# A change to a kernel

A Trainium2 kernel in raw Bass. Each change is traced through the code before it is run; then its result is given, and at the end why.

## The inputs

From the reference program:

~~~python
D_MODEL = 2048
BATCH = 1
SEQ = 256
DEPTH = 2
N_EVEN = (DEPTH + 1) // 2
N_ODD = DEPTH // 2
Q_BLOCK = 128
EPS = 1e-6
NEG_INF = -1e30
NSA_HEADS = 8
NSA_KV_HEADS = 2
NSA_GROUP = NSA_HEADS // NSA_KV_HEADS
NSA_HEAD_DIM = 128
CMP_LEN = 32
CMP_STRIDE = 16
CMP_HIDDEN = 256
SLC_LEN = 64
SLC_TOPN = 16
WINDOW = 512
MLA_HEADS = 8
MLA_Q_RANK = 512
MLA_KV_RANK = 512
MLA_NOPE = 128
MLA_ROPE = 64
MLA_V = 128
ROPE_THETA = 10000.0
FOX_HEADS = 16
FOX_HEAD_DIM = D_MODEL // FOX_HEADS
REL_BUCKETS = 32
REL_MAX_DIST = 4096
FFN_HIDDEN = ((8 * D_MODEL + 2) // 3 + 255) // 256 * 256
EVEN_SPLITS = (NSA_HEADS * NSA_HEAD_DIM, 3 * 2 * NSA_KV_HEADS * NSA_HEAD_DIM, 3 * NSA_HEADS,
               MLA_Q_RANK, MLA_KV_RANK, MLA_ROPE)
EVEN_IN = sum(EVEN_SPLITS)
EVEN_MIX = NSA_HEADS * NSA_HEAD_DIM + MLA_HEADS * MLA_V
FOX_SPLITS = (D_MODEL, D_MODEL, D_MODEL, FOX_HEADS, D_MODEL)
FOX_IN = sum(FOX_SPLITS)
kernel_name = 'hybrid_nsa_mla_fox_trunk'
~~~

The reference program's inputs, by name, type and shape:

~~~text
x: float32 [1, 256, 2048]
c: float32 [1, 2048]
positions: int32 [1, 256]
rel_bias: float32 [32, 8]
ada_w: float32 [2, 2048, 12288]
ada_b: float32 [2, 12288]
norm_mix: float32 [2, 2048]
norm_ffn: float32 [2, 2048]
ffn_w1: float32 [2, 2048, 5632]
ffn_w3: float32 [2, 2048, 5632]
ffn_w2: float32 [2, 5632, 2048]
even_w_in: float32 [1, 2048, 3672]
even_w_out: float32 [1, 2048, 2048]
nsa_gate_b: float32 [1, 24]
nsa_cmp_pos_k: float32 [1, 32, 128]
nsa_cmp_w1_k: float32 [1, 4096, 256]
nsa_cmp_w2_k: float32 [1, 256, 128]
nsa_cmp_pos_v: float32 [1, 32, 128]
nsa_cmp_w1_v: float32 [1, 4096, 256]
nsa_cmp_w2_v: float32 [1, 256, 128]
mla_q_norm: float32 [1, 512]
mla_w_uq: float32 [1, 512, 1536]
mla_kv_norm: float32 [1, 512]
mla_w_ukv: float32 [1, 512, 2048]
fox_w_in: float32 [1, 2048, 8208]
fox_w_out: float32 [1, 2048, 2048]
fox_f_b: float32 [1, 16]
fox_q_norm: float32 [1, 128]
fox_k_norm: float32 [1, 128]
final_norm: float32 [2048]
~~~

## The kernel

This version passes the check below. Parts that the changes do not touch are left out, as marked.

~~~python
from contextlib import ExitStack
import numpy as np
import concourse.bass as bass
import concourse.mybir as mybir
F32, F32R, BF16, I32 = mybir.dt.float32, mybir.dt.float32r, mybir.dt.bfloat16, mybir.dt.int32
ALU, ACT, AX = mybir.AluOpType, mybir.ActivationFunctionType, mybir.AxisListType
P, T, D, FF = 128, 256, 2048, 5632
KT = D // P
EPS, NEG = 1e-6, -1e30
RING = 4
SH1, SC1, G1, SH2, SC2, G2 = range(6)
GATES = ((0, G1), (0, G2), (1, G1), (1, G2))
GATE_OF = {"out0": 0, "down00": 1, "down01": 1, "down02": 1, "out1": 2, "down10": 3, "down11": 3, "down12": 3}
N_CMP, CMP_LEN, CMP_STRIDE = 15, 32, 16
NSA_SCALE, MLA_SCALE, FOX_SCALE = 128 ** -0.5, 192 ** -0.5, 128 ** -0.5
ADA_ORDER = [((layer, seg), kt) for layer, seg, a, b in (
    (0, G1, 0, 16), (0, SC2, 0, 16), (0, SH2, 0, 16), (0, G2, 0, 16),
    (1, SH1, 0, 8), (1, SC1, 0, 16), (1, SH1, 8, 16), (1, SC2, 0, 16), (1, G1, 0, 16), (1, SH2, 0, 16), (1, G2, 0, 16))
    for kt in range(a, b)]
ADA_DONE = {vec: n + 1 for n, (vec, kt) in enumerate(ADA_ORDER) if kt == KT - 1}
ADA_APART = (1, SH1)
ADA_BEFORE = dict(zip([v for v in ADA_DONE if v != ADA_APART][1:], [v for v in ADA_DONE if v != ADA_APART]))
BUCKET_FROM = [1, 2, 3, 4, 5, 6, 7, 8, 9, 10, 11, 12, 13, 14, 15, 16, 23, 32, 46, 64, 91, 128, 182, 256,
               363, 512, 725, 1024, 1449, 2048, 2897]
# ... lines 25 to 30 stand in the diff
S_PSG, S_PI, S_ALL = 256, 320, 322
def constants():
    c = np.zeros((P, C_ALL), np.float32)
    i = np.arange(P)
    c[:, C_ID:C_ID + P] = np.eye(P)
    c[:, C_UT:C_UT + P] = i[:, None] <= i[None, :]
    c[:, C_ONE:C_ONE + P] = 1.0
    c[:, C_NEG:C_NEG + P] = np.where(i[None, :] > i[:, None], NEG, 0.0)
    c[:, C_THR] = np.tile(np.array([NEG] + BUCKET_FROM, np.float32), 4)
    c[:, C_INV:C_INV + 32] = np.float32(10000.0) ** (-np.arange(32, dtype=np.float32) / np.float32(32))
    end = np.arange(N_CMP) * CMP_STRIDE + CMP_LEN - 1
    for tb in range(2):
        seen = end[None, :] <= (i + P * tb)[:, None]
        c[:, C_CM + 15 * tb:C_CM + 15 * tb + 15] = seen
        c[:, C_CN + 15 * tb:C_CN + 15 * tb + 15] = np.where(seen, 0.0, NEG)
# ... lines 46 to 59 left out
def spread_positions(pos):
    s = np.zeros((P, S_ALL), np.int32)
    s[:, 0:T] = pos[0]
    s[:, S_PSG:S_PI] = np.repeat(pos[0].reshape(64, 4).T, 32, axis=0)
    s[:, S_PI:] = pos[0].reshape(2, P).T
    return s
def tiled(w, starts, n, per=4):
    a = w.reshape(-1, per, P, w.shape[-1])
    return np.ascontiguousarray(np.stack([a[..., s:s + n].transpose(0, 2, 1, 3).reshape(-1, P, per * n) for s in starts]))
def laid_out(a):
    even, fox = a["even_w_in"][0], a["fox_w_in"][0]
    gates = np.concatenate([even[:, 2560:2584], even[:, 3608:3672]], axis=1)
# ... lines 72 to 86 stand in the diff
        self.src, self.nk, self.cols, self.kt0, self.vec, self.kt = src, nk, cols, kt0, vec, kt
        if kind == "a":
            self.vec, self.kt = ADA_ORDER[n]
class Chunk:
    def __init__(self, name, i, units, buf, before):
        self.name, self.i, self.units, self.buf, self.before = name, i, units, buf, before
        self.w = [u for u in units if u.kind == "w"]
# ... lines 94 to 97 left out
    def tick(self, ins, key, by=1):
        ins.then_inc(self.sem, by)
        self.value += by
        self.noted[key] = self.value
# ... lines 102 to 106 left out
class Plan:
# ... lines 108 to 111 left out
    def unit(self, kind, **kw):
        u = Unit(kind, self.s, {"w": self.w, "a": self.a, "r": self.r}[kind], self.w, self.a, self.r, **kw)
        self.s += 1
        self.w += kind == "w"
        self.a += kind == "a"
        self.r += kind == "r"
        self.kinds.append(kind)
        return u
    def chunk(self, name, i, weights, ada=0, buf=None, early=()):
        units, done = [], 0
        for j, (src, nk, cols, kt0) in enumerate(weights):
            units.append(early[j] if j < len(early) else self.unit("w", src=src, nk=nk, cols=cols, kt0=kt0))
            while done < ada * (j + 1) // len(weights):
                units.append(self.unit("a"))
                done += 1
        buf = i % 2 if buf is None else buf
        c = Chunk(name, i, units, buf, self.last[buf])
        self.last[buf] = c.key
        return c
class Up:
    def __init__(self, plan, layer, part, first, n, ada):
        self.vec = ADA_ORDER[plan.a][0] if ada else None
        assert not ada or ADA_ORDER[plan.a][1] == 0
        self.layer, self.first, self.n, self.ada = layer, first, n, ada
# ... lines 136 to 138 left out
        self.s0, self.w0, self.a0, self.before = plan.s, plan.w, plan.a, list(plan.last)
# ... lines 140 to 152 left out
        plan.last = [self.key + ("gate",), self.key + ("up",), None]
    def at(self, kind, j):
        return self.pattern.index((kind, j))
class Machine:
    def __init__(self, nc, t, ctx, known):
        self.nc, self.known, self.signals = nc, known, {}
        self.ctx = ctx
        def sb(name, shape, dt=F32):
            return ctx.enter_context(nc.sbuf_tensor(name, shape, dt))
        def overlay(*groups):
            size, made = 0, []
            for group in groups:
                with ExitStack() as one:
                    made.append([one.enter_context(nc.sbuf_tensor(n, s, d)) for n, s, d in group])
                size = max(size, sum(4 * int(np.prod(s[1:])) for _, s, _ in group))
            sb("room_" + groups[0][0][0], [P, size // 4])
            return made
        self.X = sb("X", [P, 2, D])
        self.ACC = sb("ACC", [P, D])
        self.RAW = sb("RAW", [P, RING, 2048])
        self.WHI = sb("WHI", [P, 2, 2048], F32R)
        (self.WLO,), (_, self.BF) = overlay(
            [("WLO", [P, 2, 2048], F32R)],
            [("BF_ROOM", [P, 2048], F32), ("BF", [P, 2, 32, 32], F32)])
        ((self.AHI, self.ALO), (_, self.XG), (self.O, self.KN, self.RP, self.KRO, self.HCT, self.KCT, self.VCN)) = overlay(
            [("AHI", [P, KT, T], F32R), ("ALO", [P, KT, T], F32R)],
            [("XG_ROOM", [P, KT, T], F32), ("XG", [P, KT, T], F32)],
            [("O", [P, 16, T], F32), ("KN", [P, 8, T], F32), ("RP", [P, 2, 8, 64], F32), ("KRO", [P, 2, P], F32),
             ("HCT", [P, 2, 2, 30], F32), ("KCT", [P, 32], F32), ("VCN", [P, 2, P], F32)])
        (self.GHI, self.GLO), (self.PRO,), (self.XT, self.CQH, self.CQL), (_, self.QN), (self.KT_F, self.V_F) = overlay(
            [("GHI", [P, KT, T], F32R), ("GLO", [P, KT, T], F32R)],
            [("PRO", [P, RING, 2048], F32)],
# ... lines 185 to 187 left out
        (self.BIAS, self.NV), (self.MV, self.QRK), (self.QT_F,), (self.WSH, self.WSL), (self.ACC2,) = overlay(
# ... lines 189 to 192 left out
            [("ACC2", [P, D], F32)])
        self.GROW = sb("GROW", [P, D])
# ... lines 195 to 199 left out
        (self.L, self.PT), (_, self.WTL) = overlay(
            [("L", [P, 2, 2, 384], F32), ("PT", [P, 2, 2, 384], F32)],
            [("WTL_ROOM", [P, 1024], F32), ("WTL", [P, 2048], F32R)])
        self.WTH = self.AHI[:, 8:16, :].rearrange("p k t -> p (k t)")
        self.CON = sb("CON", [P, C_ALL])
# ... lines 205 to 207 left out
        self.VC = sb("VC", [P, V_ALL])
        self.COND = sb("COND", [P, KT])
        self.GS = sb("GS", [P, 4, KT])
        self.SHM = sb("SHM", [P, 4, KT])
        self.MD = sb("MD", [P, KT])
# ... lines 213 to 232 left out
        self.ROWS = self.L[:, 1].rearrange("p a b -> p (a b)")[:, 0:512]
# ... lines 234 to 239 left out
        self.CZ = G[:, 1280:1280 + 34 * KT].rearrange("p (k z) -> p k z", z=34)
# ... lines 241 to 248 left out
        self.PS = ctx.enter_context(nc.psum_tensor("PS", [P, 8, 512], F32))
        self.ID, self.UT, self.ONE = (self.CON[:, c:c + P] for c in (C_ID, C_UT, C_ONE))
        self.pro_full = [ctx.enter_context(nc.semaphore(f"pro_full{i}")) for i in range(RING)]
        self.raw_full = [ctx.enter_context(nc.semaphore(f"raw_full{i}")) for i in range(RING)]
# ... lines 253 to 268 left out
    def acc(self, buf):
        return self.PS[:, 2 * buf:2 * buf + 2, :]
# ... lines 271 to 278 left out
    def adder(self, vec):
        return self.ACC2 if vec == ADA_APART else self.ACC
    def make_plan(self, t):
# ... lines 282 to 305 stand in the diff
            for src, nk, cols, kt0 in rows(t["cmp_in"][i], 256, per=8):
                self.cmp_in[i].append(plan.unit("r", src=src, nk=nk, cols=cols, kt0=kt0))
                self.nsa_ada.append(plan.unit("a"))
        self.mla_in = ([plan.chunk("mla", i, rows(t["mla_q"][i], 384), 1, buf=(i + 1) % 2) for i in range(4)]
                       + [plan.chunk("mla", 4 + i, rows(t["mla_kv"][i], 512), (2, 2, 1, 1)[i], buf=(i + 1) % 2) for i in range(4)])
        early, self.out_ada, self.out_order = [[], []], [], []
        for n, count in enumerate((1, 1, 1, 2, 1, 2, 1, 1)):
            src, nk, cols, kt0 = rows(t["even_out"][n % 2], 512)[n // 2]
            early[n % 2].append(plan.unit("w", src=src, nk=nk, cols=cols, kt0=kt0))
            self.out_ada.append([plan.unit("a") for _ in range(count)])
            self.out_order += [early[n % 2][-1]] + self.out_ada[-1]
        self.even_out = [plan.chunk("out0", i, rows(t["even_out"][i], 512), (0, 0, 4, 0)[i], early=early[i] if i < 2 else ()) for i in range(4)]
        def ffn(layer, ada_up, ada_down):
            parts = []
            for k, (first, n) in enumerate(((0, 4), (4, 4), (8, 3))):
# ... lines 321 to 329 left out
        self.fox_kind = [("q", 0), ("k", 0), ("f", 0), ("v", 0)] + [(kind, part) for part in (1, 2, 3) for kind in "qkv"]
        self.fox_at = {kp: s for s, kp in enumerate(self.fox_kind)}
        first = [[], []]
        for g in range(4):
            for s in range(2):
                src, nk, cols, kt0 = rows(t["fox_in"][4 * s], 512)[g]
                first[s].append(plan.unit("w", src=src, nk=nk, cols=cols, kt0=kt0))
        self.fox_in = []
        for s, (kind, part) in enumerate(self.fox_kind):
            weights = [(t["fox_f"], KT, 16, 0)] if kind == "f" else rows(t["fox_in"][4 * "qkv".index(kind) + part], 512)
            self.fox_in.append(plan.chunk("fox", s, weights, 1, buf=2 if kind == "f" else s % 2 if s < 2 else (s + 1) % 2, early=first[s] if s < 2 else ()))
        self.fox_first = sorted(self.fox_in[0].w + self.fox_in[1].w, key=lambda u: u.s)
        self.fox_g = [plan.chunk("fox_g", i, rows(t["fox_in"][12 + i], 512), (3, 2, 3, 2)[i], buf=i % 2) for i in range(4)]
        self.fox_out = [plan.chunk("out1", i, rows(t["fox_out"][i], 512), (3, 3, 3, 0)[i], buf=i % 2) for i in range(4)]
# ... lines 344 to 350 stand in the diff
                          ("out0", 3): (0, SH2), ("out1", 3): (1, SH2)}
        self.in_rows = {k: v for k, v in self.finish_at.items() if v[1] not in (G1, G2)}
        self.ahead = {1: self.ffns[0][0][0].first_units, 2: self.fox_first[:2], 3: self.ffns[1][0][0].first_units}
        self.first_unit = {units[0].n for units in self.ahead.values()}
        self.apart_free = {self.ahead[1][0].n: ("o_ready", 11), self.ahead[2][0].n: ("ada_sum", ((1, SH1), 3)),
# ... lines 356 to 360 left out
        self.norm_of = {"out0": 1, "down02": 2, "out1": 3, "down12": "final"}
        order = [("even_in", i) for i in range(7)]
        order += [("eo", 7)]
        for layer in range(2):
            order += [("norm", 2 * layer + 1, g) for g in range(4)]
            for k in range(3):
                order += [("up", layer, k), ("up", layer, k, "last")]
            if layer == 0:
# ... lines 369 to 374 stand in the diff
        name, i = key[0], key[1]
        if name == "even_in":
            return ("st_copied", key) if i < 3 else ("nv_ready", key) if i < 5 else ("st_ready", key) if i < 7 else ("gk_kept", key)
# ... lines 378 to 402 left out
    def w_view(self, tile, u):
# ... lines 404 to 407 left out
        return tile[:, (u.s if tile is self.RAW else u.n + (u.n in self.swapped)) % (RING if tile is self.RAW else 2), 0:u.nk * u.cols]
def flat(tile):
    return tile.rearrange("p a b -> p (a b)")
def sync_program(block, nc, t, out, m):
    @block.sync
    def _(sp):
        kinds = m.plan.kinds
        def load(u):
            if u.s >= RING:
                if kinds[u.s - RING] == "r":
                    sp.wait_ge(m["row_used"].sem, u.r_before - sum(k == "r" for k in kinds[u.s - RING + 1:u.s]))
                elif kinds[u.s - RING] == "w":
                    sp.wait_ge(m["lo_ready"].sem, u.w_before - sum(k == "w" for k in kinds[u.s - RING + 1:u.s]))
                else:
                    sp.wait_ge(m["ada_used"].sem, u.a_before - sum(k == "a" for k in kinds[u.s - RING + 1:u.s]))
# ... lines 423 to 431 stand in the diff
        def load_chunks(chunks):
            for c in chunks:
                for u in c.units:
                    load(u)
        def load_up(up):
            w1, w3 = t["ffn_1"][up.layer], t["ffn_3"][up.layer]
            layer, seg = up.vec or (0, 0)
            def turn(i, first):
                for j, (kind, n) in enumerate(up.pattern):
                    held, k = up.pattern[j - RING]
                    ago = j < RING
                    if first and ago:
                        sp.wait_ge(m["lo_ready"].sem, up.w0 - (RING - 1 - j))
                    elif held == "w":
                        sp.wait_ge(m["lo_ready"].sem, i * 8 + (up.w0 + k + 1 - 8 * ago))
                    else:
                        sp.wait_ge(m["ada_used"].sem, i * 4 + (up.a0 + k + 1 - 4 * ago))
                    slot = (up.s0 + j) % RING
                    if kind == "a":
                        at = slice(P * n, P * n + P) if first else bass.ds(i * (4 * P) + P * n, P)
                        sp.dma_start(m.RAW[:, slot, :], t["ada_w"][layer][at, D * seg:D * seg + D]).then_inc(m.raw_full[slot], 16)
                    else:
                        at = slice(P * up.first, P * up.first + P) if first else bass.ds(i * P + P * up.first, P)
                        of = m.first_turn[n] if first and up.peel else n
                        sp.dma_start(m.RAW[:, slot, :], (w1 if of < 4 else w3)[of % 4][at, :]).then_inc(m.raw_full[slot], 16)
            turn(0, True)
# ... lines 458 to 467 stand in the diff
        for n, u in enumerate(m.prologue):
            if isinstance(u, tuple):
# ... lines 470 to 472 left out
        load_chunks(m.even_in[3:])
        cmp_units = m.cmp_in[0] + m.cmp_in[1]
        for n, (u, a) in enumerate(zip(cmp_units, m.nsa_ada)):
            load(u)
            load(a)
            if n == 1:
                wait("ss_ready", ("even_in", 6))
                for i, name in enumerate(("nsa_cmp_w2_k", "nsa_cmp_w2_v")):
                    m["w2c_full"].tick(sp.dma_start(m.W2C[:, i], t[name][0].rearrange("(k p) n -> p k n", p=P)), "all", 16)
# ... lines 482 to 485 left out
        for up, down in m.ffns[0]:
# ... lines 487 to 492 left out
        for up, down in m.ffns[1]:
            load_up(up)
            load_chunks(down)
        for tb in range(2):
            for half, name in enumerate(("result", "result_act")):
                cols = slice(1024 * half, 1024 * half + 1024)
                sp.wait_ge(m[name].sem, m[name].at(tb))
                m["stored"].tick(sp.dma_start(out[0, P * tb:P * tb + P, cols], m.X[:, tb, cols]), "all", 16)
        sp.wait_ge(m["stored"].sem, m["stored"].at("all"))
def gpsimd_program(block, nc, t, out, m):
    @block.gpsimd
# ... lines 504 to 510 stand in the diff
                row = t["ada_b"][layer:layer + 1, D * seg + 512 * q:D * seg + 512 * q + 512]
                m["grow_bias"].tick(pool.dma_start(m.GSUM[32 * q:32 * q + 32, :], row.to_broadcast([32, 512])), k, 16)
# ... lines 513 to 517 left out
            m["gate_full"].tick(pool.dma_start(m.GROW[:], row.to_broadcast([P, D])), k, 16)
            wait("gate_full", k)
        pool.wait_ge(m["ada_sum"].sem, m["ada_sum"].at(((1, G2), 3)))
        m["gain_full"].tick(pool.dma_start(m.ACC[:], t["final_norm"].rearrange("(a n) -> a n", a=1).to_broadcast([P, D])), 0, 16)
        pool.wait_ge(m["gain_full"].sem, m["gain_full"].at(0))
def scalar_program(block, nc, t, out, m):
    @block.scalar
    def _(act):
        A = nc.scalar.activation
        def wait(name, key):
            act.wait_ge(m[name].sem, m[name].at(key))
        prepared = set()
        def hi(u):
            if u.s in prepared:
                return
            prepared.add(u.s)
            act.wait_ge(m.raw_full[u.s % RING], 16 * (u.s // RING + 1))
            if u.n in m.apart_free:
                wait(*m.apart_free[u.n])
            elif u.n >= 2 and u.n not in m.beside_ring:
                act.wait_ge(m["w_used"].sem, m.buffer_used(u))
            A(m.w_view(m.WHI, u), m.w_view(m.RAW, u), ACT.Copy).then_inc(m["hi_ready"].sem, 1)
# ... lines 540 to 590 left out
        def keep_x(n, i):
# ... lines 592 to 595 left out
            wait("gs_ready", n)
            for j in range(4):
                kt = 4 * i + j
                src = m.PS[:, 6:8, P * j:P * j + P] if i == 3 else m.tps(i % 2)[:, j, :].rearrange("p (b t) -> p b t", b=2)
                m["xg_kept"].tick(A(m.XG[:, kt, :].rearrange("p (b t) -> p b t", b=2), src, ACT.Copy, scale=m.GS[:, n, kt:kt + 1]), ("norm", n, i))
        def rows_summed(c, n, tb):
            wait("y_added", m.rows_key(c, tb))
# ... lines 603 to 607 left out
        def highs(n, g, tb=None):
# ... lines 609 to 612 left out
            for j in range(4):
                kt = 4 * g + j
# ... lines 615 to 629 left out
        m["con_full"].tick(act.dma_start(m.CON[:], t["const_table"][:, :]), 0, 16)
# ... lines 631 to 634 left out
        m["silu_done"].tick(A(m.COND[:], m.VC[:, V_C:V_C + KT], ACT.Silu), "cond")
        wait("x_full", "all")
        for i in range(4):
# ... lines 638 to 658 stand in the diff
                m["gates_ready"].tick(A(m.GATES[:], m.GATES[:], ACT.Sigmoid), 0)
                return
            chunk_done(c)
            if c.i < 5:
                wait(*(("bias_sum", 5) if c.i < 2 else ("t_done", ("even_in", 0 if c.i == 2 else c.i - 1))))
                m["st_copied"].tick(A(m.S2[:] if c.i == 1 else m.ST[:], m.acc(c.buf), ACT.Copy), c.key)
                if c.i >= 3:
                    m["nv_ready"].tick(A(m.NV[:, c.i - 3], m.acc(c.buf)[:, :, 256:512], ACT.Copy), c.key)
            else:
                squares(c.key, lambda tb: m.acc(c.buf)[:, tb, :], lambda tb: m.S2[:, tb, :])
# ... lines 669 to 700 left out
        wait("t_done", ("even_in", 6))
# ... lines 702 to 732 left out
        c0, c1, c2, c3 = (c.w for c in m.even_out)
# ... lines 734 to 789 left out
        def out_between(c, j):
            n = m.norm_of[c.key[0]]
            if c.i and j == 1:
                wait("y_added", (c.key[0], c.i - 1))
# ... lines 794 to 797 left out
        wait("y_added", ("out0", 0))
# ... lines 799 to 801 left out
        def ffn(parts, key, then, come, norm_in):
            for k, (up, down) in enumerate(parts):
# ... lines 804 to 807 left out
                def hi_at(i, j, apart=False):
                    s = up.at("w", j) if j < 8 else per
                    act.wait_ge(m.raw_full[(up.s0 + s) % RING], i * (16 * per // RING) + 16 * ((up.s0 + s) // RING + 1))
                    act.wait_ge(m["w_used"].sem, up.w0 if apart else i * 8 + (up.w0 + j - 1))
                    A(m.WHI[:, (up.w0 + j) % 2, :], m.RAW[:, (up.s0 + s) % RING, :], ACT.Copy).then_inc(m["hi_ready"].sem, 1)
                silu.loop(up.key + ("base",), up.n)
                def hidden(i, first):
# ... lines 815 to 831 left out
                    A(m.GHI[:, bass.ds(i * 4, 4), :], m.tps(0), ACT.Copy).then_inc(hs.sem, 1)
# ... lines 833 to 850 left out
                for c in down:
# ... lines 852 to 854 left out
                    if up.n == 3 and c.i:
                        wait("y_added", down[c.i - 1].key)
# ... lines 857 to 869 left out
        def fox_first(c):
# ... lines 871 to 878 left out
            kind, part = m.fox_kind[c.i]
# ... lines 880 to 937 left out
def tensor_program(block, nc, t, out, m):
    @block.tensor
    def _(pe):
        mm, turn = nc.tensor.matmul, nc.tensor.transpose
        def wait(name, key):
            pe.wait_ge(m[name].sem, m[name].at(key))
        def product(u_n, nk, cols, stat, dst, first, last, rows=(0, 1), between=None, at=2, apart=False):
            if apart:
                whi, wlo = (w.rearrange("p (k n) -> p k n", n=cols) for w in (m.WTH, m.WTL[:]))
            else:
                whi, wlo = (w[:, u_n % 2, 0:nk * cols].rearrange("p (k n) -> p k n", n=cols) for w in (m.WHI, m.WLO))
# ... lines 949 to 962 left out
        def turned_product(u, stat, dst, first, last):
            whi, wlo = (w[:, u.n % 2, 0:u.nk * u.cols].rearrange("p (k n) -> p k n", n=u.cols) for w in (m.WHI, m.WLO))
# ... lines 965 to 970 left out
        def unit(c, j, stat, ready, rows=(0, 1)):
            u = c.w[j]
            if j == 0 and c.before:
                wait(*m.freed_by(c.before))
            if ready:
                wait(*ready)
            pe.wait_ge(m["lo_ready"].sem, u.n + 1)
            if c.key in (("even_in", 7), ("fox", m.fox_at["f", 0])):
                turned_product(u, stat, m.acc(c.buf)[0:u.cols, 0, 0:T], j == 0, j == len(c.w) - 1).then_inc(m["w_used"].sem, 1)
                return
            ins = product(u.n, u.nk, u.cols, stat, lambda tb: m.acc(c.buf)[0:P if len(rows) == 2 else 30, tb, 0:u.cols],
                          j == 0, j == len(c.w) - 1, rows)
            ins.then_inc(m["w_used"].sem, 1)
# ... lines 984 to 1023 left out
        def x_turn(n, i):
            wait("y_added", ([k for k in m.norm_of if m.norm_of[k] == n][0], i))
# ... lines 1026 to 1033 left out
        def rows_turn(c, n, tb):
            wait("y_added", m.rows_key(c, tb))
# ... lines 1036 to 1048 left out
        def last_two(c, stat, ready):
            n, count = m.norm_of[c.key[0]], len(c.w)
# ... lines 1051 to 1065 left out
        def first_unit(c, n, u_n, dst, beside=None):
            whi, wlo = (w[:].rearrange("p (k n) -> p k n", n=512) for w in (m.WSH, m.WSL))
            for tb in range(2):
                for k in range(4):
                    wait("lo_split", ("norm", n, 0, tb, k))
                    xh, xl = (a[:, k, P * tb:P * tb + P] for a in (m.AHI, m.ALO))
                    mm(dst(tb), xh, whi[:, k, :], start=k == 0, stop=False)
                    mm(dst(tb), xh, wlo[:, k, :], start=False, stop=False)
                    ins = mm(dst(tb), xl, whi[:, k, :], start=False, stop=False)
                if tb == 0:
                    rows_turn(c, n, 1)
                    if n == 2:
                        finish((1, SC2), range(0, 8))
                        spread(n, 1)
                        finish((1, SC2), range(8, KT))
# ... lines 1081 to 1089 stand in the diff
            for k in ks:
                kt = u.kt0 + k
                wait("lo_split", ("norm", 0, kt))
                for tb in range(2):
                    xh, xl = (a[:, kt, P * tb:P * tb + P] for a in (m.AHI, m.ALO))
                    dst = m.acc(c.buf)[:, tb, :]
# ... lines 1096 to 1102 stand in the diff
                if c.key in m.finish_at:
                    if c.i == 3:
                        wait("xg_kept", ("norm", m.norm_of[c.key[0]], 1))
                    (vector_rows if c.key in m.in_rows else finish)(m.finish_at[c.key])
                out = c.key[0] in m.norm_of
                for j, u in enumerate(c.w):
# ... lines 1109 to 1114 left out
                    unit(c, j, stat(c, u), ready(c, j), rows)
                    if out and c.i and j == 0:
                        x_turn(m.norm_of[c.key[0]], c.i - 1)
                    if j == min(1, len(c.w) - 1) and i:
                        after(chunks[i - 1])
                    between(c, j)
# ... lines 1121 to 1127 stand in the diff
            for i in range(16):
                for a in range(3):
                    ins = mm(m.PS[:, 7, 32 * i:32 * i + 32], m.OH[q % 2][:, i, :], m.TBL[:, a].rearrange("p g h -> p (g h)"),
                             start=a == 0, stop=a == 2)
            m["bias_sum"].tick(ins, q)
# ... lines 1133 to 1141 left out
                    ins = turn(m.x_turned(g)[:, j, P * tb:P * tb + P], m.X[:, tb, at:at + P], m.ID)
            m["t_done"].tick(ins, ("norm", 0, g))
        def spread_both():
# ... lines 1145 to 1170 stand in the diff
        wait("cond_spaced", 0)
        mod_rows(0, 0)
        bias_piece(1)
        x_raw(0)
        x_raw(1)
        mod_rows(0, 1)
        spread_both()
# ... lines 1178 to 1204 stand in the diff
        def even_between(c, j):
            if c.i == 3 and j < 3:
                even_after(m.even_in[j])
        run(m.even_in[3:], lambda c, u: halves(m.AHI, m.ALO, u.kt0), lambda c, j: None, even_after, between=even_between)
        def cmp_unit(n):
            i, u = n // 4, m.cmp_in[n // 4][n % 4]
            pe.wait_ge(m.raw_full[u.s % RING], 16 * (u.s // RING + 1))
            for k in range(u.nk):
                g = 32 * (k % 4)
                ins = mm(m.PS[g:g + 32, 0, 256 * i:256 * i + 256], m.BF[:, i, u.kt0 + k, :], m.RAW[:, u.s % RING, 256 * k:256 * k + 256],
                         start=u.kt0 + k < 4, stop=u.kt0 + k >= 28)
# ... lines 1216 to 1261 left out
        wait(*m.freed_by(("even_in", 6)))
        scores(0)
        finish((0, G1))
        wait("gk_kept", ("even_in", 7))
        wait("tf_ready", ("even_in", 6))
# ... lines 1267 to 1271 left out
        wait("gates_in", ("even_in", 7))
# ... lines 1273 to 1380 left out
        def out_unit(i, j, half, within=lambda: None):
# ... lines 1382 to 1386 left out
            whi, wlo = (w[:, u.n % 2, :].rearrange("p (k n) -> p k n", n=512) for w in (m.WHI, m.WLO))
# ... lines 1388 to 1442 left out
        def ffn(parts, come, n_norm):
            for k, (up, down) in enumerate(parts):
# ... lines 1445 to 1451 left out
                def hidden(i, first):
                    for j in range(8):
                        buf, g = divmod(m.first_turn[j] if first else j, 4)
# ... lines 1455 to 1579 left out
        def fox_opening():
            q, k, f = m.fox_in[:3]
            for j, u in enumerate(m.fox_first):
# ... lines 1583 to 1593 left out
                product(u.n, 4, 512, halves(m.AHI, m.ALO, u.kt0), lambda tb: m.acc(c.buf)[:, tb, :], g == 0, g == 3).then_inc(m["w_used"].sem, 1)
# ... lines 1595 to 1599 left out
def vector_program(block, nc, t, out, m):
    @block.vector
    def _(dve):
        V = nc.vector
        TS, TT, STT = V.tensor_scalar, V.tensor_tensor, V.scalar_tensor_tensor
        def wait(name, key):
            dve.wait_ge(m[name].sem, m[name].at(key))
# ... lines 1607 to 1611 left out
        def lo(u):
            if u.s in prepared:
                return
            prepared.add(u.s)
            dve.wait_ge(m["hi_ready"].sem, u.n + 1)
            if u.n >= 2 and u.n not in m.apart_free and u.n not in m.beside_ring:
                dve.wait_ge(m["w_used"].sem, m.buffer_used(u))
            TT(m.w_view(m.WLO, u), m.w_view(m.RAW, u), m.w_view(m.WHI, u).bitcast(F32), ALU.subtract).then_inc(m["lo_ready"].sem, 1)
        def ada(u):
            v, kt, acc = u.vec, u.kt, m.adder(u.vec)
            dve.wait_ge(m.raw_full[u.s % RING], 16 * (u.s // RING + 1))
# ... lines 1623 to 1627 left out
            else:
                dve.wait_ge(m["ada_used"].sem, u.n)
                STT(out=acc[:], in0=raw, scalar=m.COND[:, kt:kt + 1], in1=acc[:], op0=ALU.mult, op1=ALU.add).then_inc(m["ada_used"].sem, 1)
        def finish(v):
            layer, seg = v
# ... lines 1633 to 1640 left out
        def modulate(layer, seg, n, total):
            bias = m.VC[:, V_ADA + 96 * layer + KT * seg:V_ADA + 96 * layer + KT * seg + KT]
# ... lines 1643 to 1647 left out
            else:
# ... lines 1649 to 1652 left out
                dve.wait_ge(m["gs_ready"].sem, m["gs_ready"].value)
# ... lines 1654 to 1710 left out
        for a, (src, rest) in enumerate(((m.DL, m.DL2), (m.DL2, m.DL3), (m.DL3, None))):
# ... lines 1712 to 1725 left out
        def angles():
# ... lines 1727 to 1731 left out
            for part in (6.28125, 0.0019350051879882812, 3.0199159819567e-07):
                link(STT(out=m.ANG[:, 0:2, :], in0=m.ANG[:, 2:4, :], scalar=-part, in1=m.ANG[:, 0:2, :], op0=ALU.mult, op1=ALU.add))
            link(TS(m.ANG[:, 0:2, :], m.ANG[:, 0:2, :], float(np.float32(3.1415925)), float(np.float32(-3.1415925)), ALU.min, ALU.max))
            link(STT(out=m.ANG[:, 2:4, :], in0=m.ANG[:, 0:2, :], scalar=-1.0, in1=m.ANG[:, 0:2, :], op0=ALU.mult, op1=ALU.min))
            m["ang_ready"].tick(TS(m.ANG[:, 2:4, :], m.ANG[:, 2:4, :], np.pi / 2, None, ALU.add), 0)
        def steps(q):
            tb, i0 = (0, 16 * q) if q < 2 else (1, 16 * (q - 2))
            if q >= 2:
                wait("bias_sum", q - 2)
            token = m.POST[:, P * tb:P * tb + P].unsqueeze(1).to_broadcast([P, 16, P])
            edge = m.PSG[:, i0:i0 + 16].unsqueeze(2).to_broadcast([P, 16, P])
            m["oh_ready"].tick(TT(m.OH[q % 2], token, edge, ALU.is_ge), q)
        def modulated(kt):
            if kt >= 4:
                wait("lo_split", ("norm", 0, kt - 4))
# ... lines 1747 to 1763 stand in the diff
        def rooted(g):
            wait("t_done", ("norm", 0, g))
            m["xg_ready"].tick(TT(m.XG[:, 4 * g:4 * g + 4, :], m.x_turned(g), m.RSP.unsqueeze(1).to_broadcast([P, 4, T]), ALU.mult), g)
        def keep_bias(q):
            tb, s0 = (0, 64 * q) if q < 2 else (1, 64 * (q - 2))
            wait("bias_sum", q)
            dst = m.BIAS[:, :, P * tb + s0:P * tb + s0 + 64].rearrange("p h s -> p s h")
            m["bias_kept"].tick(V.tensor_copy(dst, m.PS[:, 7, :].rearrange("p (s h) -> p s h", h=8)), q)
        steps(0)
        spaced()
        steps(1)
        keep_bias(0)
        steps(2)
        inverse_root(("norm", 0), 2, D)
        for tb in range(2):
            ins = TS(m.DG[:, tb, :], m.ID, m.RS[:, 3, tb:tb + 1], None, ALU.mult)
        m["diag_ready"].tick(ins, 0)
        keep_bias(1)
        wait("spread_done", 0)
# ... lines 1783 to 1809 stand in the diff
                m["gk_kept"].tick(V.tensor_copy(m.GK, m.acc(c.buf)[0:88, 0, 0:T]), c.key)
            elif c.i >= 5:
                inverse_root(c.key, 2, 512)
                wait("t_done", m.before_batch[c.key])
                for tb in range(2):
                    m["st_ready"].tick(TS(m.ST[:, tb, :], m.acc(c.buf)[:, tb, :], m.RS[:, 3, tb:tb + 1], None, ALU.mult), c.key)
        def bias_masked():
            dve.wait_ge(m["bias_kept"].sem, m["bias_kept"].value)
            after = m.CON[:, C_NEG:C_NEG + P].unsqueeze(1).to_broadcast([P, 8, P])
# ... lines 1819 to 1821 left out
        def blocks():
            link(V.memset(m.BF[:, :, :, 30:32], 0.0))
# ... lines 1824 to 1945 left out
        link(STT(out=lc, in0=m.PS[:, 4, 0:240], scalar=NSA_SCALE, in1=bc, op0=ALU.mult, op1=ALU.add))
# ... lines 1947 to 1984 left out
        c0, c1, c2, c3 = (c.w for c in m.even_out)
# ... lines 1986 to 2036 left out
        def residual(c):
            chunk_done(c)
            if c.key == ("out0", 1):
                wait("y_added", ("out0", 0))
# ... lines 2041 to 2086 left out
        def lows(n, g, tb=None):
            cols = slice(0, T) if tb is None else slice(P * tb, P * tb + P)
            for j in range(4):
                kt = 4 * g + j
# ... lines 2091 to 2119 left out
        def ffn(parts, then, come, norm_in):
            for k, (up, down) in enumerate(parts):
# ... lines 2122 to 2125 left out
                def clear(up):
                    if up.ada:
                        wait("ada_sum", (ADA_BEFORE[up.vec], 3))
                        link(V.memset(m.ACC[:], 0.0))
                per = len(up.pattern)
                def lo_at(i, s, j, apart=False):
                    dve.wait_ge(m["hi_ready"].sem, i * 8 + (up.w0 + j + 1))
                    dve.wait_ge(m["w_used"].sem, up.w0 if apart else i * 8 + (up.w0 + j - 1))
                    TT(m.WLO[:, (up.w0 + j) % 2, :], m.RAW[:, (up.s0 + s) % RING, :], m.WHI[:, (up.w0 + j) % 2, :].bitcast(F32), ALU.subtract).then_inc(m["lo_ready"].sem, 1)
                def hidden(i, first):
                    for s, (kind, j) in list(enumerate(up.pattern))[1:] + [(per, ("w", 8))]:
                        slot, full = (up.s0 + s) % RING, 16 * ((up.s0 + s) // RING + 1)
                        if kind == "a":
                            if first and j == 0:
                                clear(up)
                            dve.wait_ge(m.raw_full[slot], i * (16 * per // RING) + full)
# ... lines 2142 to 2217 left out
        def fox_first(c):
# ... lines 2219 to 2228 left out
            kind, part = m.fox_kind[c.i]
# ... lines 2230 to 2248 left out
        def fox_second(c):
            if c.key[0] == "fox_g":
                split_lo(c.key, m.GLO[:, 4 * c.i:4 * c.i + 4, :], m.tps(1), m.GHI[:, 4 * c.i:4 * c.i + 4, :])
            elif c.key[0] == "fox" and m.fox_kind[c.i][0] in "qk":
                kind, part = m.fox_kind[c.i]
# ... lines 2254 to 2332 left out
    for _ in range(2):
# ... lines 2334 to 2337 left out
~~~

## The check

Each version is built for the chip and then run in the instruction-level simulator with its race detector on. The run must end, and the outputs must be finite and agree with the reference within bounds. A version can fail by a data race, a semaphore race, a deadlock, NaN or inf, wrong values, a read of memory that it has not written, or a refusal by the build. The simulator fills memory that was never written with NaN and refuses most reads of bytes that still belong to an earlier tile.

## Change 1, to the kernel above

~~~diff
--- before.py
+++ after.py
@@ -25,6 +25,10 @@
 C_ID, C_UT, C_ONE, C_NEG, C_THR, C_INV, C_CM, C_CN = 0, 128, 256, 384, 512, 513, 545, 575
 C_BLK, C_LEAD, C_STACK, C_GROUP = 605, 609, 611, 643
 C_ALL = 647
+GROUPS = ((0, 3), (3, 4), (7, 4), (11, 3), (14, 2))
+LAST = len(GROUPS) - 1
+def row_tiles(n):
+    return 8 if n == 2 else 4
 V_C, V_MIX, V_FFN, V_QN, V_KVN, V_FQ, V_FK, V_PK = 0, 16, 48, 80, 84, 88, 89, 90
 V_PV, V_ADA, V_RB, V_RBS, V_GB, V_FB = 122, 154, 346, 354, 362, 386
 V_ALL = 387
@@ -72,15 +76,18 @@
     wide, quads = range(0, D, 512), range(0, FF, 512)
     def up(w):
         return np.stack([tiled(w[layer], quads, 512).transpose(1, 0, 2, 3).reshape(4, -1, 2048) for layer in range(2)])
+    opening = {}
+    for g, (at, n) in enumerate(GROUPS):
+        opening[f"ada_open{g}"] = np.stack([tiled(a["ada_w"][0], [D * seg + P * at], P * n, row_tiles(n))[0] for seg in (SH1, SC1)])
+        opening[f"even_open{g}"] = tiled(even[P * at:P * at + P * n], range(0, 1536, 512), 512, n)[:, 0]
     return {
-        "even_in": tiled(even, [512 * i + 24 * (i > 4) for i in range(7)], 512), "even_gates": tiled(gates, [0], 88, KT)[0, 0],
+        **opening, "even_in": tiled(even, [512 * i + 24 * (i > 4) for i in range(3, 7)], 512), "even_gates": tiled(gates, [0], 88, KT)[0, 0],
         "even_out": tiled(a["even_w_out"][0], wide, 512),
         "cmp_in": np.stack([tiled(a["nsa_cmp_w1_" + n][0], [0], 256, 8)[0] for n in "kv"]),
         "mla_q": tiled(a["mla_w_uq"][0], range(0, 1536, 384), 384), "mla_kv": tiled(a["mla_w_ukv"][0], range(0, 2048, 512), 512),
         "fox_in": tiled(fox, [*range(0, 3 * D, 512), *range(3 * D + 16, 4 * D + 16, 512)], 512), "fox_f": tiled(fox, [3 * D], 16, KT)[0, 0],
         "fox_out": tiled(a["fox_w_out"][0], wide, 512),
-        "ffn_1": up(a["ffn_w1"]), "ffn_3": up(a["ffn_w3"]), "ffn_2": np.stack([tiled(a["ffn_w2"][layer], wide, 512) for layer in range(2)]),
-        "ada_open": np.stack([tiled(a["ada_w"][0], range(D * seg, D * seg + D, 512), 512) for seg in (SH1, SC1)])}
+        "ffn_1": up(a["ffn_w1"]), "ffn_3": up(a["ffn_w3"]), "ffn_2": np.stack([tiled(a["ffn_w2"][layer], wide, 512) for layer in range(2)])}
 class Unit:
     def __init__(self, kind, s, n, w_before, a_before, r_before, src=None, nk=0, cols=0, kt0=0, vec=None, kt=0):
         self.kind, self.s, self.n, self.w_before, self.a_before, self.r_before = kind, s, n, w_before, a_before, r_before
@@ -282,24 +289,27 @@
         plan = self.plan = Plan()
         def rows(w, n, per=4):
             return [(w[k], per, n, per * k) for k in range(w.shape[0])]
-        self.prologue, self.scales = [], []
+        self.prologue, self.scales = [], [[] for _ in GROUPS]
         opening = [[], [], []]
         def scale_unit(g, i):
-            self.scales.append(plan.unit("r", vec=(0, SC1), kt=4 * i, kt0=512 * g))
-            self.prologue += [self.scales[-1], ("shift", g, i)]
+            n = GROUPS[g][1]
+            nk = row_tiles(n)
+            self.scales[g].append(plan.unit("r", src=t[f"ada_open{g}"][SC1, i], nk=nk, cols=P * n, kt=nk * i))
+            self.prologue += [self.scales[g][-1], ("shift", g, i)]
         def weight_unit(c, g):
-            src, nk, cols, kt0 = rows(t["even_in"][c], 512)[g]
-            opening[c].append(plan.unit("w", src=src, nk=nk, cols=cols, kt0=kt0))
+            at, n = GROUPS[g]
+            opening[c].append(plan.unit("w", src=t[f"even_open{g}"][c], nk=n, cols=512, kt0=at))
             self.prologue.append(opening[c][-1])
-        for g in range(4):
-            for i in range(3):
+        for g, (_, n) in enumerate(GROUPS):
+            count = KT // row_tiles(n)
+            for i in range(count - 1):
                 scale_unit(g, i)
             weight_unit(0, g)
-            scale_unit(g, 3)
+            scale_unit(g, count - 1)
             weight_unit(1, g)
             weight_unit(2, g)
-        self.even_in = [plan.chunk("even_in", i, rows(t["even_in"][i], 512), buf=i, early=opening[i]) for i in range(3)]
-        self.even_in += [plan.chunk("even_in", i, rows(t["even_in"][i], 512), 4, buf=(i + 1) % 2) for i in range(3, 7)]
+        self.even_in = [plan.chunk("even_in", i, [(u.src, u.nk, u.cols, u.kt0) for u in opening[i]], buf=i, early=opening[i]) for i in range(3)]
+        self.even_in += [plan.chunk("even_in", i, rows(t["even_in"][i - 3], 512), 4, buf=(i + 1) % 2) for i in range(3, 7)]
         self.even_in.append(plan.chunk("even_in", 7, [(t["even_gates"], KT, 88, 0)], buf=0))
         self.cmp_in, self.nsa_ada = [[], []], []
         for i in range(2):
@@ -344,7 +354,7 @@
         during = {("fox", 4): 0, ("fox", 5): 1, ("fox", 7): 2, ("fox", 8): 3, ("fox", 10): 4, ("fox", 11): 5, ("fox_g", 0): 6, ("fox_g", 1): 7}
         self.pair_in = {key: 12 + p for key, p in during.items()}
         self.ffns.append(ffn(1, (True, False, False), (none, none, none)))
-        assert plan.a == len(ADA_ORDER) and plan.r == KT + 8
+        assert plan.a == len(ADA_ORDER) and plan.r == sum(len(s) for s in self.scales) + 8
         self.pairs = [(n, h) for n in ("sel", "win", "mla") for h in (0, 2, 4, 6)] + [("fox", h) for h in range(0, 16, 2)]
         self.first_turn = [0, 4, 1, 5, 2, 6, 3, 7]
         self.finish_at = {("down00", 0): (0, G2), ("down01", 0): (1, SC1), ("down02", 0): (1, SH1), ("fox_g", 1): (1, G1), ("down10", 0): (1, G2),
@@ -369,6 +379,8 @@
                 order += [("norm", 2, g) for g in range(4)] + [("fox", s) for s, (kind, _) in enumerate(self.fox_kind) if kind in "qk"]
                 order += [("fox_g", i) for i in range(4)]
         self.before_batch = dict(zip(order[1:], order[:-1]))
+    def shift_at(self, g, i):
+        return sum(len(s) for s in self.scales[:g]) + i
     def buffer_used(self, u):
         return u.n - (3 if u.n - 1 in self.first_unit else 2 if u.n - 2 in self.first_unit or u.n in self.swapped else 1)
     def freed_by(self, key):
@@ -423,9 +435,6 @@
             slot, full = u.s % RING, m.raw_full[u.s % RING]
             if u.src is None:
                 (layer, seg), kt = u.vec, u.kt
-                if u.kind == "r":
-                    sp.dma_start(m.RAW[:, slot, :], t["ada_open"][seg, u.kt0 // 512, kt // 4]).then_inc(full, 16)
-                    return
                 sp.dma_start(m.RAW[:, slot, :], t["ada_w"][layer][P * kt:P * kt + P, D * seg:D * seg + D]).then_inc(full, 16)
                 return
             sp.dma_start(m.w_view(m.RAW, u), u.src).then_inc(full, 16)
@@ -458,10 +467,10 @@
             with sp.Fori(1, up.n) as i:
                 turn(i, False)
         def load_shift(g, i):
-            n = 4 * g + i
+            n, u = m.shift_at(g, i), m.scales[g][i]
             if n >= RING:
                 wait("shift_used", n - RING)
-            sp.dma_start(m.PRO[:, n % RING, :], t["ada_open"][SH1, g, i]).then_inc(m.pro_full[n % RING], 16)
+            sp.dma_start(m.PRO[:, n % RING, 0:u.nk * u.cols], t[f"ada_open{g}"][SH1, i]).then_inc(m.pro_full[n % RING], 16)
         def wait(name, key):
             sp.wait_ge(m[name].sem, m[name].at(key))
         m["vec_full"].tick(sp.dma_start(m.VC[:], t["vectors"][:, :]), 0, 16)
@@ -504,7 +513,7 @@
     def _(pool):
         def wait(name, key):
             pool.wait_ge(m[name].sem, m[name].at(key))
-        last_use = [("columns", 3), ("y_added", ("out0", 3)), ("y_added", ("down02", 3)), ("y_added", ("out1", 3))]
+        last_use = [("columns", LAST), ("y_added", ("out0", 3)), ("y_added", ("down02", 3)), ("y_added", ("out1", 3))]
         for k, (layer, seg) in enumerate(GATES):
             wait(*last_use[k])
             for q in range(4):
@@ -638,21 +647,23 @@
             x_squares(("norm", 0), i)
         root(("norm", 0), 2)
         def row_kept(g):
-            wait("shift_used", 4 * g + 3)
-            m["row_kept"].tick(A(m.ROWS, m.PS[:, 6, :], ACT.Copy), g)
+            n = P * GROUPS[g][1]
+            wait("shift_used", m.shift_at(g, len(m.scales[g]) - 1))
+            m["row_kept"].tick(A(m.ROWS[:, 0:n], m.PS[:, 6, 0:n], ACT.Copy), g)
         def opened(g):
             wait("gs_ready", ("open", g))
-            for kt in range(4 * g, 4 * g + 4):
+            at, n = GROUPS[g]
+            for kt in range(at, at + n):
                 m["hi_split"].tick(A(m.AHI[:, kt, :], m.XG[:, kt, :], ACT.Identity, scale=m.GS[:, 0, kt:kt + 1], bias=m.SHM[:, 0, kt:kt + 1]), ("norm", 0, kt))
         c0, c1, c2 = m.even_in[:3]
-        for g in range(4):
+        for g in range(LAST + 1):
             if g:
                 hi(c2.w[g - 1])
             hi(c0.w[g])
             row_kept(g)
             opened(g)
             hi(c1.w[g])
-        hi(c2.w[3])
+        hi(c2.w[LAST])
         def even_first(c):
             if c.i == 7:
                 wait("gates_in", c.key)
@@ -1081,9 +1092,10 @@
                     else:
                         beside(0)
             ins.then_inc(m["w_used"].sem, 1)
-        def opening_unit(c, j, ks=range(4)):
+        def opening_unit(c, j, ks=None):
             u = c.w[j]
-            whi, wlo = (w[:, u.n % 2, :].rearrange("p (k n) -> p k n", n=512) for w in (m.WHI, m.WLO))
+            ks = range(u.nk) if ks is None else ks
+            whi, wlo = (w[:, u.n % 2, 0:512 * u.nk].rearrange("p (k n) -> p k n", n=512) for w in (m.WHI, m.WLO))
             if j == 0 and c.i == 0:
                 wait("xg_ready", 3)
             pe.wait_ge(m["lo_ready"].sem, u.n + 1)
@@ -1096,7 +1108,7 @@
                     mm(dst, xh, whi[:, k, :], start=kt == 0, stop=False)
                     mm(dst, xh, wlo[:, k, :], start=False, stop=False)
                     ins = mm(dst, xl, whi[:, k, :], start=False, stop=kt == KT - 1)
-            if 3 in ks:
+            if u.nk - 1 in ks:
                 ins.then_inc(m["w_used"].sem, 1)
         def run(chunks, stat, ready, after=lambda c: None, rows=(0, 1), between=lambda c, j: None):
             for i, c in enumerate(chunks):
@@ -1121,7 +1133,7 @@
             after(chunks[-1])
         def bias_piece(q):
             wait("oh_ready", q)
-            if q == 4:
+            if q == 3:
                 wait("columns_read", 0)
             elif q:
                 wait("bias_kept", q - 1)
@@ -1145,26 +1157,27 @@
             wait("diag_ready", 0)
             m["spread_done"].tick(mm(m.PS[:, 5, 0:T], m.ONE, m.DGF, start=True, stop=True), 0)
         def cond_rows(k, src, odd, start, stop):
-            return mm(m.PS[32 * (k % 4):32 * (k % 4) + 32, 6, :], m.CZ[:, k, odd:odd + 32], src, start=start, stop=stop)
+            return mm(m.PS[32 * (k % 4):32 * (k % 4) + 32, 6, 0:src.shape[-1]], m.CZ[:, k, odd:odd + 32], src, start=start, stop=stop)
         def mod_rows(g, i):
-            u, n = m.scales[4 * g + i], 4 * g + i
+            u, n = m.scales[g][i], m.shift_at(g, i)
             pe.wait_ge(m.raw_full[u.s % RING], 16 * (u.s // RING + 1))
             if g and i == 0:
                 wait("row_kept", g - 1)
-            for k in range(4):
-                ins = cond_rows(u.kt + k, m.RAW[:, u.s % RING, 512 * k:512 * k + 512], 0, i == 0, False)
+            for k in range(u.nk):
+                ins = cond_rows(u.kt + k, m.RAW[:, u.s % RING, u.cols * k:u.cols * k + u.cols], 0, u.kt + k < 4, False)
             m["row_used"].tick(ins, ("ada", u.n))
             pe.wait_ge(m.pro_full[n % RING], 16 * (n // RING + 1))
-            for k in range(4):
-                ins = cond_rows(4 * i + k, m.PRO[:, n % RING, 512 * k:512 * k + 512], 1, False, i == 3)
+            for k in range(u.nk):
+                ins = cond_rows(u.kt + k, m.PRO[:, n % RING, u.cols * k:u.cols * k + u.cols], 1, False, u.kt + k >= KT - 4)
             m["shift_used"].tick(ins, n)
         def columns(g):
             wait("row_kept", g)
             if g < 2:
-                wait("bias_kept", (3, 5)[g])
+                wait("bias_kept", (2, 5)[g])
             both = m.PS[:, 7, 0:2 * KT].rearrange("p (s k) -> p s k", k=KT)
-            for j in range(4):
-                ins = mm(both[:, :, 4 * g + j], m.ROWS[:, P * j:P * j + P], m.CON[:, C_LEAD:C_LEAD + 2], start=True, stop=True)
+            at, n = GROUPS[g]
+            for j in range(n):
+                ins = mm(both[:, :, at + j], m.ROWS[:, P * j:P * j + P], m.CON[:, C_LEAD:C_LEAD + 2], start=True, stop=True)
             m["columns"].tick(ins, g)
         c0, c1, c2 = m.even_in[:3]
         bias_piece(0)
@@ -1178,27 +1191,38 @@
         bias_piece(2)
         mod_rows(0, 2)
         x_raw(2)
-        bias_piece(3)
         x_raw(3)
         mod_rows(0, 3)
         columns(0)
-        for g in range(1, 4):
+        for g in range(1, LAST):
+            four = GROUPS[g - 1][1] == 4
             opening_unit(c0, g - 1)
             mod_rows(g, 0)
             if g == 1:
-                bias_piece(4)
+                bias_piece(3)
             opening_unit(c1, g - 1, (0, 1))
             mod_rows(g, 1)
             if g == 1:
+                bias_piece(4)
+            opening_unit(c1, g - 1, (2, 3) if four else (2,))
+            mod_rows(g, 2)
+            if g == 1:
                 bias_piece(5)
-            opening_unit(c1, g - 1, (2, 3))
-            mod_rows(g, 2)
-            opening_unit(c2, g - 1, (0, 1))
+            if four:
+                opening_unit(c2, g - 1, (0,))
             mod_rows(g, 3)
+            opening_unit(c2, g - 1, (1,) if four else (0,))
             columns(g)
-            opening_unit(c2, g - 1, (2, 3))
+            opening_unit(c2, g - 1, (2, 3) if four else (1, 2))
+        opening_unit(c0, LAST - 1)
+        mod_rows(LAST, 0)
+        opening_unit(c1, LAST - 1)
+        mod_rows(LAST, 1)
+        opening_unit(c2, LAST - 1, (0,))
+        columns(LAST)
+        opening_unit(c2, LAST - 1, (1, 2))
         for c in (c0, c1, c2):
-            opening_unit(c, 3)
+            opening_unit(c, LAST)
         def even_after(c):
             if c.i < 7:
                 staged(c.key, (0, P) if c.i in (3, 4) else range(0, 512, P), int(c.i < 3), m.S2 if c.i == 1 else m.ST)
@@ -1747,17 +1771,18 @@
             m["tf_ready"].tick(TS(m.TF[:, kt % 4, :], m.XG[:, kt, :], m.GS[:, 0, kt:kt + 1], m.SHM[:, 0, kt:kt + 1], ALU.mult, ALU.add), ("norm", 0, kt))
         def opened(g):
             wait("columns", g)
-            at = slice(4 * g, 4 * g + 4)
+            kt0, n = GROUPS[g]
+            at = slice(kt0, kt0 + n)
             bias = m.VC[:, V_ADA:V_ADA + 6 * KT].rearrange("p (s k) -> p s k", k=KT)[:, :, at]
-            TT(m.SHM[:, 0, at], m.PS[:, 7, KT + 4 * g:KT + 4 * g + 4], bias[:, SH1], ALU.add)
+            TT(m.SHM[:, 0, at], m.PS[:, 7, KT + kt0:KT + kt0 + n], bias[:, SH1], ALU.add)
             m["columns_read"].tick(TT(m.MD[:, at], m.PS[:, 7, at], bias[:, SC1], ALU.add), g)
             dve.wait_ge(m["columns_read"].sem, m["columns_read"].value)
-            m["gs_ready"].tick(STT(out=m.GS[:, 0, at], in0=m.MD[:, at], scalar=1.0, in1=m.VC[:, V_MIX + 4 * g:V_MIX + 4 * g + 4],
+            m["gs_ready"].tick(STT(out=m.GS[:, 0, at], in0=m.MD[:, at], scalar=1.0, in1=m.VC[:, V_MIX + kt0:V_MIX + kt0 + n],
                                    op0=ALU.add, op1=ALU.mult), ("open", g))
             dve.wait_ge(m["gs_ready"].sem, m["gs_ready"].value)
-            modulated(4 * g)
-            for kt in range(4 * g, 4 * g + 4):
-                if kt % 4 < 3:
+            modulated(kt0)
+            for kt in range(kt0, kt0 + n):
+                if kt + 1 < kt0 + n:
                     modulated(kt + 1)
                 wait("tf_ready", ("norm", 0, kt))
                 split_lo(("norm", 0, kt), m.ALO[:, kt, :], m.TF[:, kt % 4, :], m.AHI[:, kt, :])
@@ -1783,27 +1808,28 @@
         link(V.tensor_copy(m.RSP, m.PS[:, 5, 0:T]))
         rooted(0)
         rooted(1)
+        c0, c1, c2 = m.even_in[:3]
         keep_bias(2)
-        steps(3)
+        lo(c0.w[0])
         rooted(2)
-        keep_bias(3)
         rooted(3)
-        c0, c1, c2 = m.even_in[:3]
-        lo(c0.w[0])
         opened(0)
         lo(c1.w[0])
-        for g in range(1, 4):
+        for g in range(1, LAST + 1):
             if g == 1:
+                steps(3)
+            lo(c2.w[g - 1])
+            if g == 1:
+                keep_bias(3)
                 steps(4)
                 steps(5)
                 keep_bias(4)
-            lo(c2.w[g - 1])
+            lo(c0.w[g])
             if g == 1:
                 keep_bias(5)
-            lo(c0.w[g])
             opened(g)
             lo(c1.w[g])
-        lo(c2.w[3])
+        lo(c2.w[LAST])
         def even_first(c):
             if c.i == 7:
                 chunk_done(c)
~~~

### Trace

1. The diff, hunk by hunk.
 - `GROUPS`, `LAST`, `row_tiles`: five opening groups of 3, 4, 4, 3, 2 k-tiles replace four of 4.
 - `laid_out`: `ada_open{g}` and `even_open{g}` are new; `even_in` keeps chunks 3 to 6 only.
 - `make_plan`: scale units are nested by group; there are five weight units per opening chunk.
 - The `plan.r` assert, `shift_at`, and the sync loads into RAW and PRO.
 - gpsimd `last_use`: ("columns", LAST).
 - Scalar `row_kept` and `opened`: bank 6, ROWS, AHI.
 - Tensor: `opening_unit`, `bias_piece`, `cond_rows`, `mod_rows`, `columns`, the opening order; banks 0 to 7.
 - Vector: `opened`, and the order of `steps`, `keep_bias` and `lo`.

2. Shapes. `tiled(ada_w, [start], P*n, row_tiles(n))[0]` is [16/per, 128, per·128·n]. The row is 4·384 = 1536, 4·512 = 2048 or 8·256 = 2048, so each fits a 2048-wide slot. The stack is over (SH1, SC1) = (0, 1), so `[SC1, i]` is legal. `even_open` is [3, 128, 512n]. `t["even_in"][i - 3]` covers chunks 3 to 6 with the same source columns. The r units number 4·4 + 2 = 18, and `plan.r` = 26 agrees with the new assert. These close.

3. Do the accumulation flags hold with eight row tiles? `start` is `u.kt + k < 4`. For group 4, trip 0 covers kt 0 to 7, so only kt 0 to 3 start, one per quadrant; `stop` falls on kt 12 to 15. By the Trainium skill's PSUM page a starting matmul clears the bits of its bank in the quadrants it writes, so four quadrants start independently. Width `src.shape[-1]` is 384, 512 or 256, and `row_kept` reads just `0:n`. No stale column is read.

4. Bank 7. Pieces 0 to 2 come first. `columns(0)` waits `bias_kept` 2. Piece 3 waits `columns_read` 0, piece 4 waits kept 3, piece 5 waits kept 4, and `columns(1)` waits kept 5. Could `columns(2)` write while DVE reads group 1? `opening_unit(c0, 1)` first waits `lo_split` of group 1, ticked after that read in `opened(1)`. It closes, and likewise for groups 3 and 4.

5. The ring, group 0: r0 r1 r2 w3 r4 w5 w6. Group 1: r7 r8 r9 w10 r11 w12 w13. DVE's early `lo(c0.w[0])` needs s = 3, loaded without a ring wait, and `hi` with n = 0 has no `w_used` wait.
 r9 needs `lo(c1.w[0])`, which follows `opened(0)`. w10 needs `lo(c2.w[0])`, whose `hi` waits `w_used` 1 from `opening_unit(c0, 0)`. Piece 3 needs `steps(3)`, now ahead of that `lo`. Piece 4 needs oh 4 and kept 3, both issued before DVE waits for sum 4. `lo(c0.w[1])` waits for two products; the second ends at c1 `(2,)`, after piece 4. Piece 5 does not need that `lo`. There is no cycle.

6. A middle trip, g = 2: `four` is true, c1 runs (0,1) then (2,3), c2 runs (0,), (1,), (2,3); the `w_used` increment falls on the part holding k = 3. At g = 1 the sizes are 3: (0,1), (2,) and (0,), (1,2). All k run once.

7. Last trip: r28 w29 r30 w31 w32. r28 needs `lo(c0.w[3])`, w29 needs r25 used, r30 needs `lo(c1.w[3])`. `mod_rows(4, 1)` follows `opening_unit(c1, 3)`. `hi(c0.w[4])`, n = 12, needs `w_used` 11, reached by that same c1 product; then `row_kept(4)` and `columns(4)`. This closes. Shift numbers run 0 to 17, and each reuse waits `shift_used` n − 4.

8. ROWS: does `row_kept(g)` overwrite it under `columns(g-1)`? It waits for the last shift of g, which PE issues after `columns(g-1)`. The Trainium skill's TensorE page says matmuls complete in program order, so this closes. TF is a four-slot ring; `modulated(kt)` waits `lo_split` kt − 4, which has ticked in DVE's earlier trips. It closes.

9. The weight count. The opening had 12 w units and now has 15. Chunks 3 to 6 were n = 12 to 27 and are now 15 to 30. The gate chunk `("even_in", 7)` was n = 28 and is now n = 31. Every later unit changes its parity. The general code follows `u.n` (`buffer_used`, `up.w0`). Is any buffer tied to a fixed parity?

10. One is: `[("BF_ROOM", [P, 2048], F32), ("BF", [P, 2, 32, 32], F32)]` overlays WLO [P, 2, 2048]. BF is floats 2048 to 4095, exactly `WLO[:, 1, :]`, with the slot fixed. The gate unit goes through `turned_product`, which reads `w[:, u.n % 2, 0:u.nk * u.cols]`, 16·88 = 1408 floats. Before, 28 % 2 = 0, beside BF. Now 31 % 2 = 1, inside BF. Nothing in the diff moves BF.

11. Is BF's write ordered after the gate product? `blocks()` begins with `link(V.memset(m.BF[:, :, :, 30:32], 0.0))`, with no wait of its own ahead of it. In the old count slot 1 was last used by n = 27, the last unit of chunk 6, so a wait for chunk 6 sufficed to free BF. In the new count it frees n ≤ 30 only; the lows of n = 31 still sit in slot 1 until PE finishes the gate unit.
 What would cover it is `chunk_done` of chunk 7 or a `t_done` of chunk 6, since PE runs `after(chunks[i - 1])` behind the gate's unit. The call of `blocks()` is left out.

12. Which way do the printed lines point? BF's padding puts it deliberately in the slot the gate did not use. ACT's `even_first(7)` waits `gates_in`, and PE waits `gk_kept` only after `scores(0)`, so the gate's evacuation can come late and need not precede `blocks()`. BF needs the compression keys and values of chunk 2, available early. An overlap of BF's writes with the gate product was harmless in the old count and is a conflict in the new one. If `lo` of the gate came after `blocks()`, it would overwrite BF instead.

13. The next units: mla starts at n = 32, slot 0, and n = 33 takes slot 1. Before, n = 29 took slot 1, so its `lo` already had to come after BF's last read. No new fault is shown there. The lines setting `swapped` and `beside_ring` are left out.

14. Weighing. The opening's flags, banks, ring and waits all close. The risk left is the odd weight count: the gate's lows now lie on BF, and the only order that the old slot needed was with chunk 6. The forecast is an unordered write of BF against PE's read of WLO slot 1, a data race, short of certain because the call of `blocks()` is not printed.

Verdict before the run: it fails with a data race (chance of passing: 37 in 100).

### Result

The version failed with a data race.

~~~text
RaceCondition: Single-core race (core 0)
WRITE(BF) without proper synchronization with prior op READ(WLO) which is PE instruction #1211, but this WRITE is only synchronized with PE instructions through #1209.
Prior Instruction I-4755 :  PE Matmult out=[dt.float32@PS_set:[[4096, 88], [1, 256]]] in=[dt.float32r@AHI_set:[[4096, 128], [1, 256]], dt.float32r@WLO_set+2048:[[4096, 128], [1, 88]]] start_tensor_calc=False stop_tensor_calc=False tile_size=(128, 128) tile_position=(0, 0) 
Current Instruction I-13368 : DVE Memset out=[dt.float32@BF_set+30:[[2048, 128], [32, 64], [1, 2]]] mode=Const constant=0  update:S[dve_step]++1
~~~

## Why change 1 failed

Another version passed the same check. Against the failing version:

~~~diff
--- before.py
+++ after.py
@@ -178,9 +178,9 @@
         self.ACC = sb("ACC", [P, D])
         self.RAW = sb("RAW", [P, RING, 2048])
         self.WHI = sb("WHI", [P, 2, 2048], F32R)
-        (self.WLO,), (_, self.BF) = overlay(
+        (self.WLO,), (self.BF,) = overlay(
             [("WLO", [P, 2, 2048], F32R)],
-            [("BF_ROOM", [P, 2048], F32), ("BF", [P, 2, 32, 32], F32)])
+            [("BF", [P, 2, 32, 32], F32)])
         ((self.AHI, self.ALO), (_, self.XG), (self.O, self.KN, self.RP, self.KRO, self.HCT, self.KCT, self.VCN)) = overlay(
             [("AHI", [P, KT, T], F32R), ("ALO", [P, KT, T], F32R)],
             [("XG_ROOM", [P, KT, T], F32), ("XG", [P, KT, T], F32)],
~~~

The change gives each of the three opening chunks five weight units instead of four, so fifteen precede chunk 3 where twelve did. The gate chunk `("even_in", 7)` moves from weight number 28 to 31, and `turned_product` reads its lows from `w[:, u.n % 2, 0:u.nk * u.cols]`: slot 0 before, slot 1 now. The message shows that read at `WLO_set+2048`, the start of slot 1. `BF`, behind `BF_ROOM` [P, 2048], lies over exactly that slot. `link(V.memset(m.BF[:, :, :, 30:32], 0.0))` is ordered with PE only through #1209, while the read is #1211, so the two are unordered.

In the passing kernel the gate's lows lay in slot 0, beside `BF`; the last weight in slot 1 was n = 27, of chunk 6.

The repair drops `BF_ROOM`, which puts `BF` over slot 0. There the last weight before the gate is n = 30, of chunk 6, as n = 27 was. It removes the overlap with the gate's read, so it is a cure and not a silenced check.

A chip would be exposed too: the Trainium skill's overview says that engines synchronize only through semaphores and that unsynced concurrent access to the same memory is a real hazard. Altered lows would give wrong gate values; not run on a chip.

The trace in hindsight. Steps 9 to 11 decided it: the gate's number going from 28 to 31, slot 1 being `BF`, and a memset with no wait printed ahead of it. The message settles the doubt left open in step 11, where the call of `blocks()` is left out: that write is ordered only through PE #1209.





Steps 12 and 13 rested partly on left-out lines.

To carry over. When a change alters how many weight units precede a point, recompute `u.n % 2` for every later unit and compare it with any buffer overlaid on one fixed slot of the pair, such as `BF` on `WLO`.
